# A change to a kernel

A Trainium2 kernel in Tile. Each change is traced through the code before it is run; then its result is given, and at the end why.

## The inputs

From the reference program:

~~~python
D_MODEL = 1024
BATCH = 1
SEQ = 512
DEPTH = 2
GRID_W = 64
CTX_LEN = 256
N_MIXERS = 2
N_ATTN_LAYERS = (DEPTH + 1) // 2
N_SSD_LAYERS = DEPTH // 2
EPS = 1e-6
HEAD_DIM = 64
N_HEADS = D_MODEL // HEAD_DIM
N_KV_HEADS = N_HEADS // 4
GQA_GROUP = N_HEADS // N_KV_HEADS
Q_DIM = N_HEADS * HEAD_DIM
KV_DIM = N_KV_HEADS * HEAD_DIM
QKV_DIM = Q_DIM + 2 * KV_DIM
Q_BLOCK = 128
ROPE_THETA = 10000.0
ROPE_AXIS_DIM = HEAD_DIM // 2
D_INNER = 2 * D_MODEL
SSM_HEAD_DIM = 64
N_SSM_HEADS = D_INNER // SSM_HEAD_DIM
N_SSM_GROUPS = 8
HEADS_PER_GROUP = N_SSM_HEADS // N_SSM_GROUPS
D_STATE = 128
D_CONV = 5
CHUNK = 128
GN = N_SSM_GROUPS * D_STATE
CONV_DIM = D_INNER + 2 * GN
SSD_IN_DIM = D_INNER + CONV_DIM + 2 * N_SSM_HEADS
D_FF = 2816
FFN_CONV = 3
kernel_name = "hybrid_gqa_ssd_prefix_dit_block"
~~~

The reference program's inputs, by name, type and shape:

~~~text
x: float32 [1, 512, 1024]
c: float32 [1, 1024]
ctx: float32 [1, 256, 1024]
c_ctx: float32 [1024]
ada_w: float32 [2, 1024, 6144]
ada_b: float32 [2, 6144]
norm_mix_w: float32 [2, 1024]
norm_ffn_w: float32 [2, 1024]
attn_w_qkv: float32 [1, 1024, 1536]
attn_q_norm: float32 [1, 64]
attn_k_norm: float32 [1, 64]
attn_w_o: float32 [1, 1024, 1024]
ssd_w_in: float32 [1, 1024, 6208]
ssd_conv_w: float32 [1, 5, 4096]
ssd_conv_b: float32 [1, 4096]
ssd_dt_bias_f: float32 [1, 8, 4]
ssd_dt_bias_b: float32 [1, 8, 4]
ssd_a_log_f: float32 [1, 8, 4]
ssd_a_log_b: float32 [1, 8, 4]
ssd_d: float32 [1, 8, 4]
ssd_norm_w: float32 [1, 2048]
ssd_w_out: float32 [1, 2048, 1024]
ffn_w_up: float32 [2, 1024, 5632]
ffn_conv_w: float32 [2, 3, 2816]
ffn_conv_b: float32 [2, 2816]
ffn_w_down: float32 [2, 2816, 1024]
~~~

## The kernel

This version passes the check below. Parts that the changes do not touch are left out, as marked.

~~~python
from contextlib import ExitStack
import numpy as np
import concourse.bass as bass
from concourse import mybir
P = 128
F32 = mybir.dt.float32
F32R = mybir.dt.float32r
AF = mybir.ActivationFunctionType
ALU = mybir.AluOpType
AX = mybir.AxisListType
PSUM = bass.MemoryType.PSUM
D = 1024
KT = D // P
L = 512
C = 256
T = L + C
HD = 64
NH = 16
NKV = 4
FF = 2816
NFT = FF // P
EPS = 1e-6
PC = {}
# ... lines 24 to 38 left out
for _i in range(2):
    for _t in range(3):
        _col(f"fw{_i}{_t}", NFT)
    _col(f"fb{_i}", NFT)
# ... lines 43 to 52 left out
class Ctx:
    pass
def t3(g, name, dt=F32, n=T):
    return g.t3p.tile([P, n], dt, tag="t3", bufs=g.n3, name=name)
def t4(g, name, dt=F32):
    return g.p.tile([P, 1024], dt, tag="t4", bufs=10, name=name)
def _r(ap):
    return ap.bitcast(F32)
def split(g, src, hi, lo, lo_engine="dve", pin=False):
    nc = g.nc
    keep = g.tc.keep_in_program_order if pin else lambda i: i
    cast = keep(nc.scalar.copy(hi, src))
    eng = nc.vector if lo_engine == "dve" else nc.gpsimd
    keep(eng.tensor_tensor(lo, src, _r(hi), ALU.subtract))
    return cast
def load_w(g, dram, lo_engine="dve", pin=False, after=None):
    st = t4(g, "wst")
    wh = t4(g, "wh", F32R)
    wl = t4(g, "wl", F32R)
    g.nc.sync.dma_start(st, dram)
    cast = split(g, st, wh, wl, lo_engine=lo_engine, pin=pin)
# ... lines 74 to 76 left out
def mm3(g, w, outs, first, last):
    wh, wl = w
    mm = g.nc.tensor.matmul
    for out, (ah, al) in outs:
        mm(out, wh, ah, start=first, stop=False)
# ... lines 82 to 84 left out
def ada(g, src, layer, chunks, m0, nm, big=True):
    nc = g.nc
    cols = nm * len(chunks) * P
    per = (1024 if big else T) // cols
    st = []
    for k0 in range(0, KT, per):
        n = min(per, KT - k0)
        t = t4(g, "wada") if big else t3(g, "wada")
        t = t[:, : n * cols]
        nc.sync.dma_start(t, src[:, k0 * cols : (k0 + n) * cols])
        st += [t[:, k * cols : (k + 1) * cols] for k in range(n)]
# ... lines 96 to 98 left out
    for k in range(KT):
        for j in range(4):
            nc.tensor.matmul(ps[32 * j : 32 * j + 32, 0:n], g.sc32[:, k, :], st[k][:, j * n : (j + 1) * n],
                             start=k == 0, stop=k == KT - 1)
    tr = g.t3p.tile([P, 512], F32, tag="t2", bufs=6, name="ada_tr")[:, 0:n]
    nc.vector.transpose(tr, ps[:, 0:n])
    yield BREAK
    tr = tr.rearrange("p (a m r) -> p a m r", a=len(chunks), r=32)
    for i, ch in reversed(list(enumerate(chunks))):
        modulation(g, tr[:, i, :, 0:2], layer, ch, m0, nm)
    yield BREAK
def modulation(g, ps, layer, ch, m0, nm, nv=2):
    nc = g.nc
    c0 = PC[f"adab{layer}"] + ch * KT + m0
    md = g.mod[layer][ch][:, m0 : m0 + nm, :nv]
    nc.vector.tensor_tensor(md, ps, g.par[:, c0 : c0 + nm].unsqueeze(2).broadcast_to([P, nm, nv]), ALU.add)
    if ch in (1, 4):
        n0 = PC[("nmix" if ch == 1 else "nffn") + str(layer)] + m0
        nc.vector.scalar_tensor_tensor(g.moda[layer][ch][:, m0 : m0 + nm, :nv], md, 1.0,
                                       g.par[:, n0 : n0 + nm].unsqueeze(2).broadcast_to([P, nm, nv]),
# ... lines 119 to 181 stand in the diff
        self.q, self.cool, self.left = [], {}, 0.0
    def add(self, gen):
        self.q.append(gen)
    def run(self, us):
        self.left = min(self.left, 0.0) + us
        self.cool = {g: n - 1 for g, n in self.cool.items() if n > 1}
        for g in list(self.q):
            while self.left > 0 and g not in self.cool:
                r = next(g, None)
                if r is None:
                    self.q.remove(g)
                    break
                if r is BREAK:
                    self.cool[g] = 3
                    self.left -= 1.0
                else:
                    self.left -= r
    def require(self, gen):
        for _ in gen:
            pass
        if gen in self.q:
            self.q.remove(gen)
    def drain(self):
        for g in self.q:
            for _ in g:
                pass
        self.q = []
def follow(g, bi):
    if g.last_act is not None:
        g.tc.add_manual_dep(bi.ins, g.last_act.ins.name, mybir.DependencyInfo(
            mybir.DependencyClass.NoSync, mybir.DependencyReason.DATA), reason="order of tables")
    g.last_act = bi
# ... lines 214 to 216 left out
def ln_exp(g):
    follow(g, g.nc.scalar.preload_act_table_set("natural_log_exp_and_others"))
def rstd_rows(g, sq, n, cols, width, name, bank):
# ... lines 220 to 225 left out
    for i, part in enumerate(sq):
        for t in range(nt):
            nc.tensor.matmul(ps[:, i * w + t * c : i * w + (t + 1) * c], part[:, t * P : (t + 1) * P], cols,
                             start=True, stop=True)
    small = lambda nm: g.p.tile([P, nt * c], F32, tag="rst", bufs=8, name=nm)
# ... lines 231 to 234 left out
    for f in ((lambda: nc.scalar.activation(y, a, AF.Ln)), (lambda: nc.scalar.activation(y, y, AF.Exp, scale=-0.5))):
        g.root = f()
        if g.tables:
            follow(g, g.root)
    nc.vector.tensor_tensor(u, y, a, ALU.mult)
    nc.vector.scalar_tensor_tensor(u, y, -0.5, u, ALU.mult, ALU.mult)
    if c == 1:
        nc.vector.scalar_tensor_tensor(a, u, 1.5, y, ALU.add, ALU.mult)
        root = lambda t: a[:, t : t + 1].broadcast_to([P, P])
    else:
        rb = t3(g, f"rb{name}", n=n)
        wide = lambda v: v.unsqueeze(2).broadcast_to([P, nt * c, P // c])
# ... lines 247 to 255 left out
def parts(x, a=0, b=1 << 30):
    x = x if isinstance(x, list) else [x]
    out, c = [], 0
    for ap in x:
        n = ap.shape[-1]
        lo, hi = max(a, c), min(b, c + n)
        if lo < hi:
            out.append((ap[:, lo - c : hi - c], lo - a, hi - a))
        c += n
    return out
def wide(g, m):
    return tuple(g.hb[:, (2 * m + i) * T : (2 * m + i + 1) * T] for i in range(2))
def both(g, m):
    return tuple(tuple(t[:, a:b] for t in wide(g, m)) for a, b in ((0, L), (L, T)))
def single(g, m):
    return tuple(g.hb[:, (2 * m + i) * L : (2 * m + i + 1) * L] for i in range(2))
def modulated(g, hl, x, rs, a, b, layer, ca, cb, v, m, pool=False, also=iter(())):
# ... lines 273 to 275 left out
    for ap, c0, c1 in parts(x[m], a, b):
        nc.vector.scalar_tensor_tensor(t[:, c0:c1], ap, g.moda[layer][ca][:, m, v : v + 1], rs[:, c0:c1],
                                       ALU.mult, ALU.mult)
    bias = g.mod[layer][cb][:, m, v : v + 1]
    hi, lo = (h[:, a:b] for h in hl)
    if pool:
        nc.scalar.activation(t, t, AF.Identity, bias=bias)
        nc.scalar.copy(hi, t)
        nc.gpsimd.tensor_tensor(lo, t, _r(hi), ALU.subtract)
        return
    nc.scalar.activation(hi, t, AF.Identity, bias=bias)
    next(also, None)
    nc.vector.scalar_tensor_tensor(lo, t, bias, _r(hi), ALU.add, ALU.subtract)
SEGS = {1: [(1, 0, C)], 0: [(0, 0, L // 2), (0, L // 2, L)]}
def ending(streams):
    return [s for i in reversed(range(len(streams))) for s in SEGS[i]]
def S(g, name):
    return g.ps.tile([P, 1024], F32, tag="S", bufs=2, name=name)
def Bank(g, name):
    return g.ps.tile([P, 512], F32, tag="B", bufs=4, name=name)
class Norm:
    def __init__(self, g, layer, ca, cb, streams, name):
        self.g, self.a, self.name, self.streams = g, (layer, ca, cb), name, streams
        self.h = list(zip(*(both(g, m) for m in range(KT)))) if len(streams) > 1 else [[single(g, m) for m in range(KT)]]
        self.acc = {}
    def sq(self, seg, x, m):
# ... lines 302 to 304 left out
        for ap, c0, c1 in parts(x[i][m], a, b):
            nc.scalar.activation(sq[:, c0:c1], ap, AF.Square)
# ... lines 307 to 313 left out
    def gen(self, seg, x, lag=2):
        i, a, b = seg
        g, nc, n = self.g, self.g.nc, b - a
        for _ in range(lag):
            yield
        rows = rstd_rows(g, self.acc[seg, 6], n, g.ones[:, :1], D, self.name, lambda nm: Bank(g, nm))
        next(rows)
        for _ in range(lag):
            yield
        rs = next(rows)[0][:, :n]
        for m in range(KT):
            modulated(g, self.h[i][m], x[i], rs, a, b, *self.a, self.streams[i][1], m,
                      pool=m in ((1, 4) if a else (1, 3, 5, 7)))
            yield
def gemm_in(g, tiles, h, off, segs):
    for run in segs:
        for ps, w in tiles:
            for k in range(KT):
                ks = slice(k * P, (k + 1) * P)
                mm3(g, (w[0][:, ks], w[1][:, ks]),
                    [(ps[:, off[i] + a : off[i] + b], tuple(t[:, a:b] for t in h[i][k])) for i, a, b in run],
# ... lines 335 to 341 left out
    for _ in gemm_in(g, tiles, norm.h, (0, L), [[s] for s in ends]):
        next(bg, None)
    for _ in bg:
        pass
    return [ps for ps, _ in tiles]
def attention(g, fill, X, late):
    nc, I = g.nc, g.I
# ... lines 349 to 352 left out
    for ch in (3, 4, 5):
        g.mod[1][ch] = g.p.tile([P, KT, 2], F32, name=f"mod1{ch}")
# ... lines 355 to 364 left out
    def slab_tile(name):
        if not spare:
            return t3(g, name, F32R)
        tag, bufs, n = spare.pop(0)
        return g.t3p.tile([P, n], F32R, tag=tag, bufs=bufs, name=name)[:, :W6]
    def slab():
        k = len(slabs)
        slabs.append(None)
        st = t4(g, "wst")[:, :W6]
# ... lines 374 to 395 left out
        for _ in range(n):
# ... lines 397 to 401 left out
    sums = [t3(g, "acc", n=L)]
# ... lines 403 to 450 left out
    for _ in loads[0]:
# ... lines 452 to 498 left out
    for _ in mods:
# ... lines 500 to 502 left out
    raw = [t3(g, f"raw{j}") for j in range(6)]
# ... lines 504 to 507 left out
    def values():
        for t in range(T // P):
            h, c0 = (hl, t * P) if t < 4 else (hc, t * P - L)
# ... lines 511 to 518 left out
    def normed(qs, gain, eng):
# ... lines 520 to 528 left out
        for r in rstd_rows(g, sq, T, g.blk, HD, "q", Bk):
            if r is not BREAK:
                pt, c0, c1 = r
# ... lines 532 to 547 left out
    def qproj(p):
        st = t4(g, "wst")
# ... lines 550 to 557 left out
        for h, c0, n in ((hc, L, C), (hl, 0, L)):
# ... lines 559 to 579 left out
    class Pair:
        def __init__(self, p):
            self.p, self.kv = p, p // 2
            self.todo = []
# ... lines 584 to 681 left out
    for gen in early:
        for _ in gen:
# ... lines 684 to 700 left out
    items = [adas.pop(0) if o == "a" else qproj(int(o)) for o in "4a567aaaaa"]
    tails = []
    def stream():
# ... lines 704 to 706 left out
        for i, it in enumerate(items):
# ... lines 708 to 713 left out
            else:
                next(it)
                tails.append([2, it])
                yield 1.95
    def spread(us):
        nonlocal owed
        for e in list(tails):
            e[0] -= 1
            if e[0] == 0:
                for _ in e[1]:
                    pass
                tails.remove(e)
        owed += us
        while owed > 0:
            r = next(side, None)
            if r is None:
                return
            owed -= r
    owed, side = 0.0, stream()
# ... lines 733 to 736 left out
    for i, _ in enumerate(vals):
# ... lines 738 to 743 left out
        if i == 16:
            next(side)
        if i == 36:
            next(items[0])
    for gen in (m, qgen[1], qgen[2]):
        for _ in gen:
            pass
    late_step = None
    for p in range(NH // 2):
        m = iter(())
        if p < 7:
            m = pairs[p + 1].maxima()
        for t, todo in enumerate(pairs[p].steps()):
# ... lines 757 to 760 left out
            if p < 6:
                if t in (0, 3, 4, 5):
                    next(prep[p])
                if t == 6:
                    for _ in prep[p]:
                        pass
# ... lines 767 to 770 left out
            if p == 6 and t < 5:
# ... lines 772 to 774 left out
                wos.append(load_w(g, I["w_o"][t * P : (t + 1) * P], after=exps[-1]))
# ... lines 776 to 784 left out
            if p == 6 and t < 3:
                spread(1.9)
                if t == 2:
                    for _ in side:
                        pass
                    for _, gen in tails:
                        for _ in gen:
                            pass
# ... lines 793 to 796 left out
def down(g, ws, acts, gate, streams, x, order, norm=None, ms=range(KT), side=iter(()), lead=False):
    nc = g.nc
    bg = iter(())
    def products(m, ps, ks):
        cols = slice(m * P, (m + 1) * P)
        for i, a, b, o in ps:
            for k in ks:
                wh, wl = ws[k]
                mm3(g, (wh[:, cols], wl[:, cols]), [(o, tuple(t[:, a:b] for t in acts[k][i]))],
                    k == 0, k == len(ws) - 1)
    tiles = lambda group: [(i, a, b, Bank(g, f"ps_d{i}")[:, : b - a]) for i, a, b in group]
    ready = {}
    for n, group in enumerate(order):
        for m in ms:
            if lead and n == 0:
                if m % 4 == 0:
                    for j in range(m, m + 4):
                        ready[j] = tiles(group)
                        products(j, ready[j], range(len(ws) - 1))
                ps = ready[m]
                products(m, ps, range(len(ws) - 1, len(ws)))
            else:
                ps = tiles(group)
                products(m, ps, range(len(ws)))
            for i, a, b, o in ps:
                for ap, c0, c1 in parts(x[i][m], a, b):
                    v = streams[i][1]
                    nc.vector.scalar_tensor_tensor(ap, o[:, c0:c1], gate[:, m, v : v + 1], ap, ALU.mult, ALU.add)
                if norm:
                    norm.sq((i, a, b), x, m)
            next(bg, None)
            next(side, None)
        if norm:
            for _ in bg:
                pass
            bg = norm.gen(group[0], x, 2)
    return bg
def ffn(g, layer, streams, x, h, first, nxt=None, side=iter(()), after=()):
    nc, I = g.nc, g.I
    ns = len(streams)
    tot = sum(n for n, _ in streams)
    off = [0, L]
    cw = [g.par[:, PC[f"fw{layer}{t}"] : PC[f"fw{layer}{t}"] + NFT] for t in range(3)]
    cb = g.par[:, PC[f"fb{layer}"] : PC[f"fb{layer}"] + NFT]
    whole = [[(i, 0, n) for i, (n, _) in enumerate(streams)]]
    def gemm(t):
        if t % NFT == 0:
            ps = first[t // NFT]
        else:
            w = load_w(g, I["wup"][layer, t], after=g.root if t % NFT == 1 else None)
            if t % NFT == 1:
                out = []
                for i in range(ns):
                    ps = Bank(g, "ps_up1")
                    for _ in gemm_in(g, [(ps, w)], h, (0, 0), [[s] for s in whole[0] if s[0] == i]):
                        pass
                    out.append((ps, [i]))
                return [(ps[:, : streams[i][0]], off[i], off[i] + streams[i][0], i) for ps, (i,) in out]
            ps = S(g, "ps_up")
            for _ in gemm_in(g, [(ps, w)], h, off, [[s] for s in whole[0]]):
                pass
# ... lines 858 to 864 stand in the diff
        pg = gemm(f)
        cv = t3(g, "cv", n=tot)
        w0, w1, w2 = (c[:, f : f + 1] for c in cw)
        for ps, a, b, _ in pg:
            nc.scalar.activation(cv[:, a:b], ps, AF.Identity, scale=w1, bias=cb[:, f : f + 1])
        for i in range(ns):
            a, b = off[i], off[i] + streams[i][0]
            ps, o = next((ps, o) for ps, o, e, j in pg if j in (None, i))
# ... lines 873 to 884 stand in the diff
        hls = hidden()
        for i in range(ns):
            split(g, hd[:, off[i] : off[i] + streams[i][0]], *hls[i])
        return hls
    half = tot // 2
    x_, y_ = slice(0, half), slice(half, tot)
    fast = FAST[layer]
    mats = [wide(g, k) if ns > 1 else h[0][k] for k in range(KT)]
    cut = lambda pairs, s: [tuple(t[:, s] for t in pair) for pair in pairs]
    K2 = KT // 2
    B = {"11": cut(mats[:K2], x_), "21": cut(mats[K2:], x_), "22": cut(mats[K2:], y_), "t": [[], [], [], []]}
    def sums_of_h():
        for k in range(K2):
            (ah, al), (bh, bl) = h[0][k], h[0][k + K2]
            a, b = t3(g, "ha", n=L), t3(g, "hb", n=L)
            for o, hi, lo in ((a, ah, al), (b, bh, bl)):
                nc.vector.tensor_tensor(o, _r(hi), _r(lo), ALU.add)
            t12, t34 = t3(g, "t12", n=L), t3(g, "t34", n=L)
            nc.vector.tensor_tensor(t12[:, x_], a[:, x_], a[:, y_], ALU.subtract)
            nc.vector.tensor_tensor(t34[:, x_], b[:, y_], a[:, y_], ALU.subtract)
            nc.vector.scalar_tensor_tensor(t12[:, y_], b[:, y_], -1.0, t12[:, x_], ALU.mult, ALU.subtract)
            nc.vector.scalar_tensor_tensor(t34[:, y_], t12[:, y_], -1.0, b[:, x_], ALU.mult, ALU.subtract)
            for i, t in enumerate((t12, t34)):
                pair = single(g, KT + k) if i else tuple(g.t3p.tile([P, L], F32R, tag="T", bufs=KT, name=nm)
                                                         for nm in ("th", "tl"))
                split(g, t, *pair)
                for j, c in enumerate((x_, y_)):
                    B["t"][2 * i + j].append(tuple(t[:, c] for t in pair))
            yield
# ... lines 914 to 921 stand in the diff
                    yield
            op(ax, ay, ax)
            op(ay, by, ay)
            yield
            op(bx, by, bx)
            op(by, ax, by)
            op(bx, bx, ax)
# ... lines 929 to 937 stand in the diff
            (xh, xl), (yh, yl) = (tuple(t[:, c] for t in mats[k]) for c in (x_, y_))
            t = t3(g, "ha")
            u, v = t[:, x_], t[:, y_]
            nc.vector.tensor_tensor(u, _r(xh), _r(yh), ALU.subtract)
            nc.vector.tensor_tensor(v, _r(xl), _r(yl), ALU.subtract)
# ... lines 943 to 960 stand in the diff
        a22 = g.t3p.tile([P, 1024], F32R, tag="wc", bufs=2, name="wh")
        split(g, st, a22[:, x], a22[:, y])
        w = {"11": cols(w[0], x), "12": cols(w[0], y), "22": (a22[:, x], a22[:, y]),
# ... lines 964 to 984 stand in the diff
        mm = nc.tensor.matmul
        wh, wl = w
        for k, (ah, al) in enumerate(moving):
            ks = slice(k * P, (k + 1) * P)
            for i, (u, v) in enumerate(((wh, ah), (wh, al), (wl, ah))):
                mm(out, u[:, ks], v, start=first and k == i == 0, stop=k == K2 - 1 and i == 2,
                   skip_group_check=not first)
    def up7(f, prev, last=False):
        w = quarters(f) if ns > 1 else weights7(f)
        ps = S(g, "ps_up")
        a, b, c = ps[:, :half], Bank(g, "ps_up2")[:, :half], ps[:, 512 : 512 + half]
        G, U = t3(g, "cg", n=tot), t3(g, "hd", n=tot)
        def second():
            product(b, w("12"), B["21"], True)
            nc.vector.tensor_tensor(U[:, x_], U[:, x_], b, ALU.add)
        def fourth():
            product(a, w("22"), B["t"][3], False)
            nc.scalar.activation(G[:, x_], a, AF.Identity, scale=-1.0)
        def third():
            product(c, w("s4"), B["22"], False)
            nc.vector.tensor_tensor(U[:, y_], U[:, y_], c, ALU.add)
        def taps():
            cv = t3(g, "cv", n=tot)
            w0, w1, w2 = (t[:, f : f + 1] for t in cw)
            nc.scalar.activation(cv, G, AF.Identity, scale=w1, bias=cb[:, f : f + 1])
            for i in range(ns):
                o, e = off[i], off[i] + streams[i][0]
                nc.vector.scalar_tensor_tensor(cv[:, o + 1 : e], G[:, o : e - 1], w0, cv[:, o + 1 : e], ALU.mult, ALU.add)
                nc.vector.scalar_tensor_tensor(cv[:, o : e - 1], G[:, o + 1 : e], w2, cv[:, o : e - 1], ALU.mult, ALU.add)
            follow(g, nc.scalar.activation(cv, cv, AF.Silu))
            return cv
        def finish(cv):
            nc.vector.tensor_tensor(U, U, cv, ALU.mult)
            acts[f] = hidden()
            for i, pair in enumerate(acts[f]):
                split(g, U[:, off[i] : off[i] + streams[i][0]], *pair)
        product(a, w("11"), B["11"], True)
        nc.scalar.copy(U[:, x_], a)
        product(c, w("s1"), B["t"][0], True)
        if not last:
            next(prev, None)
# ... lines 1026 to 1031 stand in the diff
        nc.scalar.copy(G[:, y_], a)
        nc.vector.scalar_tensor_tensor(G[:, y_], c, -1.0, G[:, y_], ALU.mult, ALU.subtract)
        if last:
            next(prev, None)
            fourth()
            cv = taps()
            second()
            third()
            finish(cv)
            return iter(())
        def tail():
            fourth()
            yield
            third()
            finish(taps())
            yield
# ... lines 1048 to 1054 stand in the diff
    def flush(fs, order, norm=None, after=None, side=side, lead=False):
        ws = [load_w(g, I["wdown"][layer, f * P : (f + 1) * P]) for f in fs]
        if after:
# ... lines 1058 to 1067 stand in the diff
            else:
                tail = up7(f, tail, last=bool(nxt) and f == NFT - 1)
                if nxt:
# ... lines 1071 to 1081 stand in the diff
        if not nxt and f == NFT - 1:
            flush(pend, whole, side=tail)
        pend = fs
    if nxt:
        side.finish()
        g.phn.close()
        g.t3p, g.n3 = g.phn.enter_context(g.tc.tile_pool(name="pn", bufs=1)), 18
        ln_exp(g)
    return flush(pend, [[s] for s in ending(streams)], nxt, after, lead=bool(nxt)), wf
def ssd(g, x, norm, wf, bg, close):
    nc, I, tc = g.nc, g.I, g.tc
    par = lambda name, j, rows=P: g.par[:rows, PC[name] + j : PC[name] + j + 1]
    h = norm.h
    ps_dt, ps_x0 = first_tiles(g, wf, norm, bg)
    ph = ExitStack()
    pool = lambda n, **k: ph.enter_context(tc.tile_pool(name=n, bufs=1, **k))
    dp = pool("dram", space=bass.MemoryType.DRAM)
    xd = dp.tile([D, L], F32, name="xd")
# ... lines 1100 to 1103 left out
    g.t3p, g.n3 = pool("pt"), 9
    TW = L + 2 + C
    t3 = lambda g, nm, dt=F32: g.t3p.tile([P, TW], dt, tag="t3", bufs=g.n3, name=nm)
    t2 = lambda nm, dt=F32, n=512: g.t3p.tile([P, n], dt, tag="t2", bufs=31, name=nm)
    small = lambda nm, shape: g.t3p.tile(shape, F32, name=nm)
    tok = lambda t: slice(t * P + (2 if t >= 4 else 0), (t + 1) * P + (2 if t >= 4 else 0))
    def gemm(w, streams):
        ps = S(g, "ps_in")
        for _ in gemm_in(g, [(ps, w)], h, (0, L), [[(i, 0, (L, C)[i])] for i in streams]):
            pass
# ... lines 1114 to 1117 left out
    follow(g, nc.scalar.activation(na, par("alog", 0), AF.Exp))
    nc.vector.tensor_scalar(na, na, -1.0, None, ALU.mult)
    TH = T // 2
    r64 = lambda nm: t3(g, nm)[:, :TH]
    e, u, d0, dt = r64("dte"), r64("dtu"), r64("dtd"), r64("dt")
    for i in range(2):
        hs, src = slice(i * H2, (i + 1) * H2), ps[i * H2 : (i + 1) * H2, i * TH : (i + 1) * TH]
        nc.scalar.activation(e[hs], src, AF.Abs, bias=par("dtb", 0)[hs])
        nc.scalar.activation(dt[hs], src, AF.Relu, bias=par("dtb", 0)[hs])
    follow(g, nc.scalar.activation(e, e, AF.Exp, scale=-1.0))
# ... lines 1128 to 1130 left out
    follow(g, nc.scalar.activation(lnu, u, AF.Ln))
# ... lines 1132 to 1141 left out
    for i in range(0, P, H2):
        f, b = slice(i, i + 32), slice(i + 32, i + 64)
        nc.vector.tensor_tensor_scan(acs[f], msk[f], la[f], 0.0, ALU.mult, ALU.add)
        nc.vector.tensor_tensor_scan(acs[b, ::-1], msk[b], la[b, ::-1], 0.0, ALU.mult, ALU.add)
    follow(g, nc.scalar.activation(la, acs, AF.Exp))
    ad, ead = dp.tile([H2, L], F32, name="ad"), dp.tile([H2, L], F32, name="ead")
    for dst, src in ((ad, acs), (ead, la)):
        nc.sync.dma_start(dst[:, :TH], src[:H2])
        nc.sync.dma_start(dst[:, TH:], src[H2:, : L - TH])
    raws = [small(f"raw{i}", [P, TW + 4]) for i in range(2)]
    for r in raws:
        for c0 in (0, L + 2, TW + 2):
            nc.vector.memset(r[:, c0 : c0 + 2], 0.0)
    raw_n = [0]
    late = []
    def conv(ps, j, both, cv):
        raw = raws[raw_n[0] % 2]
        raw_n[0] += 1
        n = TW if both else L
        nc.scalar.copy(raw[:, 2 : 2 + L], ps[:, :L])
        if both:
            nc.scalar.copy(raw[:, L + 4 : L + 4 + C], ps[:, L:T])
        nc.scalar.activation(cv, raw[:, 2 : 2 + n], AF.Identity, scale=par("sw2", j), bias=par("sb", j))
        for tap in (0, 1, 3, 4):
            i = nc.vector.scalar_tensor_tensor(cv, raw[:, tap : tap + n], par(f"sw{tap}", j), cv, ALU.mult, ALU.add)
            while late:
                g.tc.add_manual_dep(i.ins, late.pop().ins.name, mybir.DependencyInfo(
                    mybir.DependencyClass.NoSync, mybir.DependencyReason.DATA), reason="PSUM first")
        follow(g, nc.scalar.activation(cv, cv, AF.Silu))
        return cv
    class Group:
        pass
    def inproj(gi):
        G = Group()
        ld = lambda i: load_w(g, I["win"][6 * gi + i], after=g.root if gi == 0 and i <= 3 else None)
        G.x = []
        for j in range(2):
            ps = ps_x0 if gi == j == 0 else gemm(ld(j), (1, 0))
            G.x.append(conv(ps, 2 * gi + j, True, t3(g, "xf")))
            yield G
        for name, i, st in (("B", 2, (1, 0)), ("C", 3, (0,))):
            ps = gemm(ld(i), st)
# ... lines 1184 to 1187 left out
        for j in range(2):
            ps = gemm(ld(4 + j), (0,))
            z = t2("z")
            follow(g, nc.scalar.activation(z, ps[:, :L], AF.Silu))
            G.z.append(z)
# ... lines 1193 to 1196 left out
    def core(gi, G):
        xt = g.t3p.tile([P, nt, 256], F32, tag="xt", bufs=1, name="xt")
        for t0, t1 in ((0, 2), (2, 4), (4, nt)):
            pt = Bank(g, "ps_xt")
            for t in range(t0, t1):
                for j in range(2):
                    c0 = (t - t0) * 256 + j * P
                    nc.tensor.transpose(pt[:, c0 : c0 + P], G.x[j][:, tok(t)], g.ident)
# ... lines 1205 to 1207 left out
        for t0, t1 in ((0, 4), (4, nt)):
            pt = Bank(g, "ps_bt")
            for t in range(t0, t1):
                nc.tensor.transpose(pt[:, (t - t0) * P : (t - t0 + 1) * P], G.B[:, tok(t)], g.ident)
            nc.scalar.copy(Bt[:, t0 * P : t1 * P], pt[:, : (t1 - t0) * P])
        def weighted(d, t0, t1):
            w = t3(g, "xw")[:, : (t1 - t0) * 256].rearrange("p (t r q) -> p t r q", r=4, q=HD)
            h0 = d * 32 + 4 * gi
            nc.vector.tensor_tensor(w, xt[:, t0:t1].rearrange("p t (r q) -> p t r q", q=HD),
                                    dw[:, t0:t1, h0 : h0 + 4].unsqueeze(3).broadcast_to([P, t1 - t0, 4, HD]), ALU.mult)
            return {t: w[:, t - t0].rearrange("p r q -> p (r q)") for t in range(t0, t1)}
        st = []
        def state(i, xw):
# ... lines 1221 to 1229 left out
            else:
                nc.gpsimd.tensor_tensor(hn.rearrange("p (d r q) -> p d r q", d=2, r=4),
                                        st[-1].rearrange("p (d r q) -> p d r q", d=2, r=4),
                                        dec[:, i, :, 4 * gi : 4 * gi + 4].unsqueeze(3).broadcast_to([P, 2, 4, HD]),
                                        ALU.mult)
                nc.vector.tensor_tensor(hn, hn, ps, ALU.add)
            st.append(hn)
# ... lines 1237 to 1242 left out
        cb = t2("cb")
# ... lines 1244 to 1247 left out
        for r in range(4):
            hd = 4 * gi + r
# ... lines 1250 to 1272 left out
        for pr in range(2):
# ... lines 1274 to 1280 left out
            for d in range(2):
                po = Bank(g, "ps_yo")
                for c in range(4):
                    s = st[3 - c if d else c]
                    c0 = d * 256 + pr * P
# ... lines 1286 to 1309 left out
    for gi in range(8):
        i = -1
        for G in inproj(gi):
# ... lines 1313 to 1318 left out
            if gi == 0 and i == 3:
# ... lines 1320 to 1328 left out
                for d, row in ((0, P - 1), (1, 0)):
                    nc.tensor.matmul(pe[:, d * nt * 32 : (d + 1) * nt * 32], g.ident[:, row : row + 1].broadcast_to([P, P]),
# ... lines 1331 to 1334 left out
                for i, (tf, tb) in enumerate(steps):
                    follow(g, nc.scalar.activation(dec[:, i, 0], pev[:, 0, tf], AF.Exp))
                    follow(g, nc.scalar.activation(dec[:, i, 1], pev[:, 1, tb], AF.Exp))
                dw = small("dw", [P, nt, H2])
                for d in range(2):
                    hs = slice(d * 32, d * 32 + 32)
                    nc.vector.tensor_tensor(dw[:, :, hs], pev[:, d], acsT[:, :, hs], ALU.subtract)
                follow(g, nc.scalar.activation(dw, dw, AF.Exp))
                nc.vector.tensor_tensor(dw, dw, dtT, ALU.mult)
                for d, t in enumerate((4, 5)):
                    hs = slice(d * 32, d * 32 + 32)
# ... lines 1346 to 1357 left out
    def ysplit():
        j = len(ys)
        w = par("snw", j)
        hi, lo = single(g, j) if j < 12 else (t2("yh", F32R), t2("yl", F32R))
        nc.scalar.activation(hi, gated[j], AF.Identity, scale=w)
        nc.vector.scalar_tensor_tensor(lo, gated[j], w, _r(hi), ALU.mult, ALU.subtract)
        ys.append((hi, lo))
    gate = g.mod[1][2]
    rs = t2("rsy")
    def add_out(m, ps, a, b):
        t = t2("wot")
        nc.vector.scalar_tensor_tensor(t[:, a:b], ps, gate[:, m, 0:1], rs[:, a:b], ALU.mult, ALU.mult)
        for ap, c0, c1 in parts(xn[m], a, b):
            nc.vector.tensor_tensor(ap, ap, t[:, a + c0 : a + c1], ALU.add)
    po = [S(g, "ps_wo") for _ in range(2)]
    pm = [po[i // 2][:, (i % 2) * 512 : (i % 2) * 512 + L] for i in range(4)]
    def m_tile(m, ws, ps, a, b, ks, bg=iter(())):
        for k in ks:
            c0 = (k % 8) * P
            mm3(g, tuple(w[:, c0 : c0 + P] for w in ws[k // 8]), [(ps, tuple(t[:, a:b] for t in ys[k]))],
                k == 0, k == 15)
            if k % 2:
                next(bg, None)
    wm = lambda m, ii=range(2): [load_w(g, I["wout1"][m - 4, i]) for i in ii]
    for kp in range(8):
        if kp == 4:
            ws, ps = wm(4, (0,)), Bank(g, "ps_wo")
            m_tile(4, ws, ps, 0, L, range(2 * 4))
        w = load_w(g, I["wout0"][kp])
        if kp == 4:
            ws += wm(4, (1,))
        for kk in range(2):
            ysplit()
            k = 2 * kp + kk
            for i in range(4):
                c0 = kk * 512 + i * P
                mm3(g, (w[0][:, c0 : c0 + P], w[1][:, c0 : c0 + P]), [(pm[i], ys[k])], k == 0, k == 15)
        next(prev, None)
    ln_exp(g)
    norm = rstd_rows(g, acc[0], L, g.ones[:, :1], 2 * D, "y", lambda nm: Bank(g, nm))
    next(norm)
    m_tile(4, ws, ps, 0, L, range(2 * 4, 16))
# ... lines 1400 to 1402 left out
    nxt = Norm(g, 1, 4, 3, [(L, 0)], "f1")
    for m in range(4):
        for seg in SEGS[0]:
            nxt.sq(seg, [xn], m)
    for m in (4, 5):
        if m > 4:
            ws, ps = wm(m), Bank(g, "ps_wo")
            m_tile(m, ws, ps, 0, L, range(16))
        add_out(m, ps, 0, L)
        for seg in SEGS[0]:
            nxt.sq(seg, [xn], m)
    wt = [wm(m) for m in (6, 7)]
    wf = firsts(g, I["wup"][1, 0], I["wup"][1, NFT])
    bg = iter(())
    for seg in SEGS[0]:
        _, a, b = seg
        for m in (6, 7):
            ps = Bank(g, "ps_wo")[:, : b - a]
            m_tile(m, wt[m - 6], ps, a, b, range(16), bg)
            with g.tc.high_priority(400):
                add_out(m, ps, a, b)
                nxt.sq(seg, [xn], m)
        for _ in bg:
            pass
        bg = nxt.gen(seg, [xn], 2 if a == 0 else 4)
    first = first_tiles(g, wf, nxt, bg)
    ph.close()
    return [xn], nxt, first
def body(nc, tc, I, out, dbg=None):
    g = Ctx()
    g.nc, g.tc, g.I = nc, tc, I
    g.last_act, g.tables = None, False
    es = ExitStack()
    pool = g.pool = lambda n, st=es, **k: st.enter_context(tc.tile_pool(name=n, bufs=1, **k))
    g.const, g.p = pool("const"), pool("p")
    g.ps = g.t3p = None
    phx, pha = ExitStack(), ExitStack()
    X = pool("x", phx).tile([P, KT, T], F32, name="X")
    g.t3p, g.n3 = pool("pa", pha), 18
    g.dp = pool("adram", pha, space=bass.MemoryType.DRAM)
    g.ps = pool("ps", space=PSUM)
    cst = g.cst = g.const.tile([P, CST_COS], F32, name="cst")
    g.cs = g.t3p.tile([P, 2 * L], F32, name="cs")
    g.cos, g.sin = g.cs[:, :L], g.cs[:, L:]
    g.par = g.const.tile([P, NPAR], F32, name="par")
    for m in range(0, KT, 2):
        nc.sync.dma_start(X[:, m : m + 2, :L], I["xT"][m * P : (m + 2) * P].rearrange("(k p) t -> p k t", p=P))
    nc.sync.dma_start(g.par[:, :NEARLY], I["par"][:, :NEARLY])
# ... lines 1451 to 1466 left out
    for i in range(6):
        fill.add(ada(g, I["adaB"][i], 0, (2 + i // 2,), 4 * (i % 2), 4))
    streams = [(L, 0), (C, 1)]
    x = [[X[:, m, a:b] for m in range(KT)] for a, b in ((0, L), (L, T))]
    def project(fs, ws):
        for i in range(2):
            for m in range(KT):
                down(g, ws, [g.oT[f] for f in fs], g.mod[0][2], streams, x, [[(i, 0, streams[i][0])]], ms=[m])
                yield 3 * len(fs) * streams[i][0] / 2400
    def late(ws, fs):
        fill.add(project(fs, ws))
    g.silu = g.p.tile([P, 2 * KT], F32, name="silu")
    g.hb = g.p.tile([P, 24 * L], F32R, name="hb")
    attention(g, fill, X, late)
    fill.drain()
    g.tables = True
    nrm = Norm(g, 0, 4, 3, streams, "f0")
    ws = [load_w(g, I["w_o"][f * P : (f + 1) * P]) for f in ((0, 1, 2), (3, 4), (5, 6, 7))[-1]]
    wf = firsts(g, I["wup"][0, 0], I["wup"][0, NFT])
    bg = down(g, ws, [g.oT[f] for f in ((0, 1, 2), (3, 4), (5, 6, 7))[-1]], g.mod[0][2], streams, x, [[s] for s in ending(streams)], nrm)
# ... lines 1487 to 1493 stand in the diff
    def dump():
        for m in range(KT):
            for i in range(2):
                nc.sync.dma_start(out[m * P : (m + 1) * P, i * L : i * L + streams[i][0]], x[i][m])
        return g.phn.close(), phf.close(), phx.close(), es.close()
# ... lines 1499 to 1505 stand in the diff
        g.phn.close()
        phf.close()
        phx.close()
    x, nrm, first = ssd(g, x, nxt, wf, bg, close)
    phf = ExitStack()
    g.t3p, g.n3 = pool("pg", phf), 10
    g.t3p.tile([P, 16], F32, name="shift0")
    if not (dbg and dbg.get("stage") == 3):
        ffn(g, 1, [(L, 0)], x, nrm.h, first)
    for c0 in (0, C):
        for m in range(KT):
            nc.sync.dma_start(out[m * P : (m + 1) * P, c0 : c0 + C], x[0][m][:, c0 : c0 + C])
    phf.close()
    es.close()
def host(inputs):
    f = {k: np.asarray(v) for k, v in inputs.items()}
# ... lines 1522 to 1540 left out
    for nm, key in (("alog", "ssd_a_log"), ("dtb", "ssd_dt_bias")):
        par[:, PC[nm]] = np.tile(np.concatenate([f[key + "_f"][0].reshape(-1), f[key + "_b"][0].reshape(-1)]), 2)
    win = f["ssd_w_in"][0]
    wint = tilesM(win[:, :6144])
    order = np.array([[16 + 2 * i, 17 + 2 * i, 32 + i, 40 + i, 2 * i, 2 * i + 1] for i in range(8)]).reshape(-1)
    wdt = np.concatenate([win[:, 6144:], win[:, 6144:]], 1)
# ... lines 1547 to 1562 left out
    half = HD // 2
    inv = np.float32(10000.0) ** (-np.arange(0, half, 2, dtype=np.float32) / np.float32(half))
# ... lines 1565 to 1568 left out
    return {
        "cst": cst, "par": par,
        "xT": ct(f["x"][0].T), "ctxT": ct(f["ctx"][0].T),
        "adaA": ct(f["ada_w"][0][:, : 2 * D].reshape(KT, P, 2, KT, 4, 32).transpose(3, 1, 0, 4, 2, 5)).reshape(KT, P, 2 * D),
        "adaB": ct(f["ada_w"][0][:, 2 * D : 5 * D].reshape(KT, P, 6, 4, 4, 32).transpose(2, 1, 0, 4, 3, 5)).reshape(6, P, KT * 512),
        "adaT": ct(np.concatenate([f["ada_w"][0][:, 5 * D :].T, f["ada_w"][1].T])).reshape(7 * KT, P, D),
        "cflat": np.concatenate([f["c"][0], f["c_ctx"]])[None],
        "wslab": ct(wqk[:, :, slab].reshape(KT, P, 6 * P)),
        "wq": tilesM(wqkv[:, 4 * P : NH * HD]),
        "wv": ct(wqkv[:, nqk:].reshape(2, 4, P, 256).transpose(0, 2, 1, 3)).reshape(2, P, 1024),
        "w_o": f["attn_w_o"][0],
        "wup": np.stack([tilesM(f["ffn_w_up"][i]) for i in range(2)]),
        "wdown": f["ffn_w_down"],
        "win": wint[order],
        "wdt": tilesM(wdt)[0],
# ... lines 1584 to 1586 left out
def kernel(**inputs):
# ... lines 1588 to 1596 left out
    out = nc.dram_tensor("out_dram", (D, L), F32, kind="ExternalOutput").ap()
# ... lines 1598 to 1601 left out
~~~

## The check

Each version is built for the chip and then run in the instruction-level simulator with its race detector on. The run must end, and the outputs must be finite and agree with the reference within bounds. A version can fail by a data race, a semaphore race, a deadlock, NaN or inf, wrong values, a read of memory that it has not written, or a refusal by the build. The simulator fills memory that was never written with NaN and refuses most reads of bytes that still belong to an earlier tile. Tile gives a tile its slot at its first write; tiles of one tag take their slots in the order in which the code first writes them, while other ready work may be reordered; a deadlock over slots is found when the kernel is built. The race detector takes semaphore waits and drains, with what follows from them, as order. Queue order serves between TensorE's matmuls and transposes, except in the row-tile case below; on another engine it does not order a compute instruction's write after an earlier compute instruction's read, whatever the distance. It also counts as data races, when nothing orders them, two engines on one PSUM bank and 32-partition quadrant, reads included; two matmuls from different row tiles of one tiling mode into one bank and quadrant; and two Pool instructions in which different Q7 cores both read or both write the same 16 partitions, the cores being counted from each operand's start partition. A wait on an engine's compute instruction covers its earlier compute instructions. Most reads of SBUF or PSUM bytes last written under another tensor's name are refused, padding included.

## Change 1, to the kernel above

~~~diff
--- before.py
+++ after.py
@@ -119,63 +119,39 @@
                                        ALU.add, ALU.mult)
 def ada_dve(g):
     nc = g.nc
-    cb = g.t3p.tile([P, 2 * D], F32, name="cb")
-    nc.sync.dma_start(cb, g.I["cflat"].broadcast_to([P, 2 * D]))
-    follow(g, nc.scalar.activation(cb, cb, AF.Silu))
+    cb = g.t3p.tile([P, D], F32, name="cb"), raw(g, "cb")
+    for v in range(2):
+        nc.sync.dma_start(cb[v], g.I["cflat"][:, v * D : (v + 1) * D].broadcast_to([P, D]))
+        follow(g, nc.scalar.activation(cb[v], cb[v], AF.Silu))
     for layer, ch, nv in [(0, 5, 2)] + [(1, ch, 2 if ch < 2 else 1) for ch in range(6)]:
         md = g.mod[layer][ch]
         for m in range(KT):
             w = g.t3p.tile([P, D], F32, tag="wada", bufs=2, name="wada")
-            nc.sync.dma_start(w, g.I["adaT"][(ch + 1 if layer else 0) * KT + m])
+            (nc.sync if nv == 2 else nc.gpsimd).dma_start(w, g.I["adaT"][(ch + 1 if layer else 0) * KT + m])
             for v in range(nv):
                 junk = w if v == nv - 1 else g.tb[:, 12 * T - D :]
                 g.tc.keep_in_program_order(nc.vector.scalar_tensor_tensor(
-                    junk, w, 1.0, cb[:, v * D : (v + 1) * D], ALU.mult, ALU.mult, accum_out=md[:, m, v : v + 1]))
+                    junk, w, 1.0, cb[v], ALU.mult, ALU.mult, accum_out=md[:, m, v : v + 1]))
                 yield
         modulation(g, md[:, :, :nv], layer, ch, 0, KT, nv)
-        g.pairs_done = (layer, ch) == (1, 1) or getattr(g, "pairs_done", False)
-FAST = range(10, NFT), range(9, NFT)
-def block_sums(g):
-    nc = g.nc
-    x, y = slice(0, C), slice(C, 2 * C)
-    for layer, f in [(i, f) for i in range(2) for f in FAST[i]]:
-        w = g.I["wup"][layer]
-        ds = g.sums[layer, f] = tuple(g.wdp.tile([P, 1024], F32, name=f"d{j}_{layer}_{f}") for j in (1, 2))
-        for half in range(2):
-            part = lambda ap: ap.rearrange("p (b h c) -> p b h c", b=2, h=2)[:, :, half]
-            a, b = (g.t3p.tile([P, 2 * C], F32, tag="ws", bufs=4, name="wsum") for _ in range(2))
-            two = lambda t: t.rearrange("p (b c) -> p b c", b=2)
-            nc.gpsimd.dma_start(two(a), part(w[NFT + f]))
-            nc.gpsimd.dma_start(two(b), part(w[f]))
-            yield
-            add = lambda o, u, v: nc.gpsimd.tensor_tensor(o, u, v, ALU.add)
-            add(b[:, y], b[:, x], b[:, y])
-            add(b[:, x], a[:, x], b[:, x])
-            add(a[:, x], a[:, x], b[:, y])
-            add(a[:, y], a[:, y], a[:, x])
-            nc.gpsimd.dma_start(part(ds[0]), two(b))
-            nc.gpsimd.dma_start(part(ds[1]), two(a))
-            yield
+        g.pairs_done = (layer, ch) == (1, 1) or g.pairs_done
+FAST = range(9, NFT), range(7, NFT)
+def raw(g, name):
+    return g.t3p.tile([P, 1024], F32, tag="raw", bufs=4, name=name)
 class Background:
-    def __init__(self, often, sums):
-        self.often, self.sums, self.t, self.i = often, sums, None, 0
+    def __init__(self, g, often):
+        self.g, self.often, self.t, self.i = g, often, iter(()), 0
     def __iter__(self):
         return self
     def __next__(self):
         i, self.i = self.i, self.i + 1
-        end = object()
         if i < 50 or i % 2 == 0:
-            if next(self.often, end) is end:
-                self.often = iter(())
-        if self.t and next(self.t, end) is end:
-            self.t = None
-        n = i % 3 == 0 if self.t else i % 4 != 3 if i > 60 else 1
-        for _ in range(n):
-            next(self.sums, None)
+            next(self.often, None)
+        for _ in range(2 if self.g.pairs_done else 1):
+            next(self.t, None)
     def finish(self):
-        for gen in (self.often, self.sums):
-            for _ in gen:
-                pass
+        for _ in self.often:
+            pass
 BREAK = object()
 class Fill:
     def __init__(self):
@@ -858,7 +834,7 @@
         return [(ps[:, :tot], 0, tot, None)]
     def hidden():
         gap = 48 * (ns - 1)
-        pair = [g.t3p.tile([P, (tot + gap + 63) // 64 * 64], F32R, tag="hd", bufs=8 if nxt else 9, name=nm)
+        pair = [g.t3p.tile([P, (tot + gap + 63) // 64 * 64], F32R, tag="hd", bufs=6 if nxt else 9, name=nm)
                 for nm in ("hdh", "hdl")]
         return [tuple(t[:, off[i] + i * gap : off[i] + streams[i][0] + i * gap] for t in pair) for i in range(ns)]
     def up(f):
@@ -873,12 +849,13 @@
             nc.vector.scalar_tensor_tensor(cv[:, a + 1 : b], ps[:, a - o : b - o - 1], w0, cv[:, a + 1 : b], ALU.mult, ALU.add)
             nc.vector.scalar_tensor_tensor(cv[:, a : b - 1], ps[:, a - o + 1 : b - o], w2, cv[:, a : b - 1], ALU.mult, ALU.add)
         follow(g, nc.scalar.activation(cv, cv, AF.Silu))
-        some = (2, 2, 2, 3)[f] if ns > 1 and f < 4 else 1
+        some = (3, 3, 3, 3, 1, 3)[f] if ns > 1 and f < 6 else 1
         for _ in range(some):
             next(side, None)
         pu = gemm(NFT + f)
         for _ in range(some):
             next(side, None)
+        ahead(f + 1)
         hd = t3(g, "hd", n=tot)
         for ps, a, b, _ in pu:
             nc.vector.tensor_tensor(hd[:, a:b], cv[:, a:b], ps, ALU.mult)
@@ -914,8 +891,10 @@
     def sums_of_both():
         op = lambda o, u, v, f=ALU.subtract: nc.gpsimd.tensor_tensor(o, u, v, f)
         for k in range(K2):
+            while k and not g.pairs_done:
+                yield
             (ah, al), (bh, bl) = mats[k], mats[k + K2]
-            ax, ay, bx, by = (g.t3p.tile([P, 2 * C], F32, tag="ws", bufs=4, name="tsum")[:, :half] for _ in range(4))
+            (ax, ay), (bx, by) = ((t[:, :half], t[:, half:tot]) for t in (raw(g, "tsum") for _ in range(2)))
             for o, hi, lo, c in ((ax, ah, al, x_), (ay, ah, al, y_), (by, bh, bl, y_), (bx, bh, bl, x_)):
                 op(o, _r(hi[:, c]), _r(lo[:, c]), ALU.add)
                 if c == y_:
@@ -929,9 +908,10 @@
             for i, src in enumerate((by, ay, bx)):
                 c0 = (3 * k + i) * tot
                 assert c0 + tot <= 12 * T - D or g.pairs_done
-                t = tuple(g.tb[:, c0 + j * half : c0 + (j + 1) * half] for j in range(2))
-                split(g, src, *t, lo_engine="pool")
-                B["t"][i + 1].append(t)
+                hi, lo = (g.tb[:, c0 + j * half : c0 + (j + 1) * half] for j in range(2))
+                nc.gpsimd.tensor_copy(hi, src)
+                op(lo, src, _r(hi))
+                B["t"][i + 1].append((hi, lo))
                 yield
     def last_sums():
         for k in range(K2):
@@ -943,18 +923,32 @@
             nc.vector.tensor_tensor(u, u, v, ALU.add)
             split(g, u, yh, yl)
             B["t"][0].append((yh, yl))
+    sums = {}
+    def ahead(f):
+        if f not in fast:
+            return
+        x, y = slice(0, 512), slice(512, 1024)
+        a, b = (raw(g, "raw") if ns > 1 else t4(g, "raw") for _ in range(2))
+        nc.gpsimd.dma_start(b, I["wup"][layer, f])
+        nc.gpsimd.dma_start(a, I["wup"][layer, NFT + f])
+        add = lambda o, u, v: nc.gpsimd.tensor_tensor(o, u, v, ALU.add)
+        add(b[:, y], b[:, x], b[:, y])
+        add(b[:, x], a[:, x], b[:, x])
+        add(a[:, x], a[:, x], b[:, y])
+        add(a[:, y], a[:, y], a[:, x])
+        sums[f] = b, a
     def weights7(f):
         x, y = slice(0, 512), slice(512, 1024)
         cols = lambda w, s: tuple(t[:, s] for t in w)
         w = []
         if f == fast[0]:
             g.t3p.tile([P, 16], F32, name="shift")
-        d1, d2 = g.sums[layer, f]
-        for tag, bufs, src in (("wa", 8, I["wup"][layer, NFT + f]), ("wa", 8, d1), ("wb", 4, d2)):
-            st = t4(g, "wst")
-            nc.sync.dma_start(st, src)
+        for tag, bufs, src in (("wa", 8, None), ("wa", 8, sums[f][0]), ("wb", 4, sums[f][1])):
+            if src is None:
+                src = t4(g, "wst")
+                nc.sync.dma_start(src, I["wup"][layer, NFT + f])
             pair = tuple(g.t3p.tile([P, 1024], F32R, tag=tag, bufs=bufs, name=nm) for nm in ("wh", "wl"))
-            split(g, st, *pair)
+            split(g, src, *pair)
             w.append(pair)
         st = t4(g, "wst")[:, x]
         nc.sync.dma_start(st, I["wup"][layer, f, :, 512:])
@@ -964,21 +958,23 @@
              "s1": cols(w[1], y), "s3": cols(w[1], x), "s2": cols(w[2], x), "s4": cols(w[2], y)}
         return lambda name: w[name]
     def quarters(f):
-        d1, d2 = g.sums[layer, f]
-        up_, gt_ = I["wup"][layer, NFT + f], I["wup"][layer, f]
-        src = {"11": (up_, 0), "12": (up_, 1), "22": (gt_, 1), "s3": (d1, 0), "s1": (d1, 1), "s2": (d2, 0), "s4": (d2, 1)}
+        d1, d2 = sums.pop(f)
         made = {}
         def quarter(name):
             if name not in made:
-                names = next(ns_ for ns_ in (("11", "s1"), ("22", "s4"), ("s2", "12"), ("s3",)) if name in ns_)
-                st = t4(g, "wst")
-                for j, nm in enumerate(names):
-                    d, i = src[nm]
-                    nc.sync.dma_start(st[:, 512 * j : 512 * j + 512], d[:, 512 * i : 512 * i + 512])
-                for j, nm in enumerate(names):
-                    t = t4(g, "wq", F32R)
-                    made[nm] = t[:, :512], t[:, 512:]
-                    split(g, st[:, 512 * j : 512 * j + 512], *made[nm])
+                if name == "11":
+                    st = t4(g, "wst")
+                    nc.sync.dma_start(st, I["wup"][layer, NFT + f])
+                    made["1"] = st
+                elif name == "22":
+                    st = t4(g, "wst")[:, :512]
+                    nc.sync.dma_start(st, I["wup"][layer, f, :, 512:])
+                src = {"11": lambda: st[:, :512], "12": lambda: made["1"][:, 512:], "22": lambda: st,
+                       "s3": lambda: d1[:, :512], "s1": lambda: d1[:, 512:],
+                       "s2": lambda: d2[:, :512], "s4": lambda: d2[:, 512:]}[name]()
+                t = t4(g, "wq", F32R)
+                made[name] = t[:, :512], t[:, 512:]
+                split(g, src, *made[name])
             return made[name]
         return quarter
     def product(out, w, moving, first):
@@ -1026,6 +1022,7 @@
         product(a, w("s2"), B["t"][1], False)
         nc.scalar.copy(U[:, y_], a)
         next(prev, None)
+        ahead(f + 1)
         if not last:
             second()
         product(a, w("s3"), B["t"][2], False)
@@ -1048,7 +1045,7 @@
         return tail()
     gate = g.mod[layer][5]
     segs, f = [], 0
-    for n in [3] + [2] * 8 + [3] if nxt else [2] * 11:
+    for n in [2] * 9 + [1, 3] if nxt else [2] * 11:
         segs.append(range(f, f + n))
         f += n
     acts, pend, wf = {}, None, []
@@ -1058,10 +1055,10 @@
             wf.extend(firsts(g, *after))
         return down(g, ws, [acts.pop(f) for f in fs], gate, streams, x, order, norm, side=side, lead=lead)
     tail = iter(())
-    sums = sums_of_h()
+    tsums = sums_of_h()
     for fs in segs:
         for j, f in enumerate(fs):
-            if nxt and f == 5:
+            if nxt and f == 4:
                 side.t = sums_of_both()
             if f not in fast:
                 acts[f] = up(f)
@@ -1071,11 +1068,11 @@
                     for _ in range(2):
                         next(side)
             if not nxt and 0 < f < 5:
-                next(sums)
+                next(tsums)
             if nxt and f == fast[0] - 1:
-                for _ in side.t or ():
+                assert g.pairs_done
+                for _ in side.t:
                     pass
-                side.t = None
                 last_sums()
             if j == 0 and pend and (nxt or f < NFT - 2):
                 flush(pend, whole)
@@ -1487,7 +1484,7 @@
     first = first_tiles(g, wf, nrm, bg)
     pha.close()
     phf = ExitStack()
-    g.wdp, g.sums = pool("wd", space=bass.MemoryType.DRAM), {}
+    g.pairs_done = False
     g.t3p, g.n3 = pool("pf", phf), 6
     g.phn = ExitStack()
     g.tb = pool("pt7", g.phn).tile([P, 12 * T], F32R, name="tb")
@@ -1499,7 +1496,7 @@
     if dbg and dbg.get("stage") == 1:
         return dump()
     nxt = Norm(g, 1, 1, 0, streams, "s")
-    bg, wf = ffn(g, 0, streams, x, nrm.h, first, nxt, Background(ada_dve(g), block_sums(g)), (I["wdt"], I["win"][0]))
+    bg, wf = ffn(g, 0, streams, x, nrm.h, first, nxt, Background(g, ada_dve(g)), (I["wdt"], I["win"][0]))
     if dbg and dbg.get("stage") == 2:
         return dump()
     def close():
~~~

### Trace

1. The diff, hunk by hunk.
- `ada_dve`: `cb` becomes a [P,1024] tile plus one tile of new tag "raw" (4 slots of 4 KiB); `wada` loads go to the Pool queue when nv is 1.
- `block_sums` and its DRAM pool go; `FAST` starts at 9 and 7; `Background` keeps `often` and `t`.
- `hidden`: tag "hd" 8 to 6 slots in layer 0. `up`: new `some`, plus `ahead(f + 1)`.
- `sums_of_both`: "raw" replaces "ws", a wait on `pairs_done`, and the split is done on Pool.
- New `ahead`; `weights7` and `quarters` read its tiles.
- `up7` calls `ahead(f + 1)`; segments become `[2] * 9 + [1, 3]`; `side.t` starts at f = 4; an assert appears at f = 8.
- `body`: `g.pairs_done = False`; new `Background` arguments.

2. `cb`. Could a half be unwritten or misread? Each v loads `cflat[:, v*D:(v+1)*D]` into a whole [P,1024] tile, and Silu works in place. With v = 0 and 1 the stt reads `cb[v]`, the same values as the old slices. With nv = 1 only `cb[0]` is read. The last use of `cb[1]` is (1,1), after which its raw slot can be released. The `wada` load is F32 to F32, so Pool's queue merely carries a plain DMA.

3. Does `assert g.pairs_done` hold when f = 8? The generator yields 16 times for each of (0,5), (1,0), (1,1), 48 in all; the flag is set on call 49. `Background` advances `often` on every call while i < 50. Calls before the check: `up` f = 0..3 make 6 each (24), f = 4 makes 2, f = 5 makes 6, f = 6, 7, 8 make 2 each: 38. Flushes at f = 2, 4, 6 call `next(side, None)` once for each of 8 m: 24. The total is 62, at least 49. The flush at f = 8 is printed after the assert and is not needed. The assert holds, and `while k and not g.pairs_done: yield` ends before the drain `for _ in side.t`.

4. Tag "raw", 4 slots: can first writes deadlock? Early: `cb[1]` takes 1, k = 0 of `sums_of_both` takes 2, so 3. k = 1 waits for `pairs_done`, by which time every use of `cb[1]` has been emitted. `ahead(9)` is issued in `up(8)`, after call 62. It takes 2 with at most one k's 2 tiles in flight, so 4. If a yield falls between the first writes of one k's two tiles, the order is tsum, raw, raw, tsum, still 4.

5. Later trips of "raw". `up7(f)` pops f's two tiles. The s4 split sits in `third`, run from the tail in `up7(f+1)`. There the sequence is 11, s1, `next(prev)` (fourth, "22"), s2, `next(prev)` (third, "s4"), then `ahead(f + 2)`. So f's tiles have their last reader before f+2's are first written: f+1's 2 plus f+2's 2 make 4. At f = 9 `prev` is `iter(())`. At f = 21 `ahead(22)` returns because 22 is not in `fast`, and f = 20's s4 comes through `next(prev)` in the `last` branch. The count closes.

6. Tag "hd", 6 slots, two per f. Up to f = 8: f = 0, 1, 2 hold 6, then `flush` of (0,1) frees 4; f = 3, 4 bring it to 6, and so on; f = 8 holds 6, 7, 8. In the fast part finish(f) runs inside `up7(f+1)`: at f = 10, acts 8 and 9 are live, 4 tiles, then flushed. At the end (16,17) are flushed at f = 18, then (18) at f = 19, after acts[18] was made by the tail in `up7(19)`. Then 19, 20, 21 fill exactly 6. The segment sum is 18 + 1 + 3 = 22. Segment (18) gives `len(ws) - 1` = 0, so k = 0 is both first and last, a legal one-member group.

7. `ahead` arithmetic against `block_sums`. The old `part`/`two` views put columns 0:512 of w in x and 512:1024 in y, one half at a time; the new slices do so at full width. The four adds are the same in the same order, `b` to d1 and `a` to d2. In `quarters` s3 = d1[:, :512], s1 = d1[:, 512:], s2 = d2[:, :512], s4 = d2[:, 512:], as in the old `src`. Each raw tile is wholly written by its DMA before an add. Consecutive Pool ops all start at partition 0, so each core meets its own partitions, and Tile adds the semaphores for DMA to Pool.

8. `quarters` closures. `st` is bound only in branches "11" and "22"; only the lambda of `name` is called, so no unbound read. "12" needs `made["1"]`: "11" is always asked first in `up7`. The "11" staging t4 tile lives until the "12" split, at `second()`; even at f = 21, where it comes after `fourth`, the intermediate t4 tiles free themselves through matmuls already emitted. One long holder out of 10 slots is no cycle.

9. Layer 1. `up(6)` calls `ahead(7)` with two t4 tiles. Flushing (4,5) adds 6 t4 tiles, so 8 of 10, then `weights7(7)` reads the raws at its start, before `ahead(8)`. The staging tile for the `None` source is loaded before its split. `sums_of_h` advances at f = 1..4, before 7, and writes `single(g, KT + k)` and "T", not h, so `up(5)` and `up(6)` read intact h.

10. Layer 0 operands. Is h spoiled early? `last_sums` rewrites y halves of mats[0..3] after `up(8)`, the last plain GEMM; B "11", "21", "22" do not name those halves. `g.tb`: k = 0 ends at 3*768 = 2304, below 8192 where junk is written; k = 3, i = 1 ends at 8448, after `pairs_done`. The assert covers it, and Tile orders the DVE junk against Pool's write.

11. Pool split: `nc.gpsimd.tensor_copy(hi, src)` then `op(lo, src, _r(hi))`. Both operands are SBUF, legal for Pool. The output dtype is F32R, as Pool's `lo` already was. `lo` is computed from the stored hi, so hi + lo follows src whatever the rounding, given that the copy rounds into F32R; the Trainium skill does not say how that copy rounds. This is the one residual doubt, for precision only.

12. Space in pool "pf", in bytes: cb -4096, ws -8192, raw +16384, hd -2*3328 = -6656. The sum is -2560, so it shrinks. Layer 1 adds no tag. `side.finish()` drains `often` before `phn` closes and `g.t3p` is replaced; `side.t` was emptied at f = 8.

13. Weighing. No slot count exceeds its tag, the assert has 13 calls to spare, the sums match the old ones, and every new read has an earlier writer under its own name. The riskiest access is `ahead`'s first write into "raw" while f's tiles are held; it closes with `next(prev, None)` placed just before `ahead(f + 1)`. The forecast is a pass, with the Pool copy to F32R and unprinted lines as the remaining risk.

Verdict before the run: it passes the check (chance of passing: 85 in 100).

### Result

The version passed the check.

## Why change 1 passed

A near version read memory that it had not written, or went out of bounds:

~~~text
RuntimeError: Attempt to read data for sbuf tensor mod05_95 (id: 18) accessed memory that's uninitialized
~~~

From that version to this one:

~~~diff
--- before.py
+++ after.py
@@ -136,5 +136,5 @@
         modulation(g, md[:, :, :nv], layer, ch, 0, KT, nv)
         g.pairs_done = (layer, ch) == (1, 1) or g.pairs_done
-FAST = range(10, NFT), range(7, NFT)
+FAST = range(9, NFT), range(7, NFT)
 def raw(g, name):
     return g.t3p.tile([P, 1024], F32, tag="raw", bufs=4, name=name)
@@ -850,5 +850,5 @@
             nc.vector.scalar_tensor_tensor(cv[:, a : b - 1], ps[:, a - o + 1 : b - o], w2, cv[:, a : b - 1], ALU.mult, ALU.add)
         follow(g, nc.scalar.activation(cv, cv, AF.Silu))
-        some = (2, 2, 2, 3)[f] if ns > 1 and f < 4 else 1
+        some = (3, 3, 3, 3, 1, 3)[f] if ns > 1 and f < 6 else 1
         for _ in range(some):
             next(side, None)
@@ -1046,5 +1046,5 @@
     gate = g.mod[layer][5]
     segs, f = [], 0
-    for n in [1] + [2] * 9 + [3] if nxt else [2] * 11:
+    for n in [2] * 9 + [1, 3] if nxt else [2] * 11:
         segs.append(range(f, f + n))
         f += n
~~~

The first read of layer 0's gate is where it could most easily have broken. `down` reads `gate[:, m, v : v + 1]`, which is `g.mod[0][5]`, and that is filled only as `side` is advanced. `ada_dve` yields 16 times for (0, 5), once per m and v; the 17th call runs `modulation`, which adds the bias. So 17 calls must come before the first flush.

In this version the segments start (0,1), (2,3), so the first flush follows `up(2)`. The tuple starting `(3, 3, 3` gives 6 calls per `up`, hence 18. The kernel before the change also had 18, with a first segment of 3 and flush after `up(3)`: 4 + 4 + 4 + 6.

The near version's first segment was 1. Its flush followed `up(1)` after 8 calls, and `down` adds one call per m. At m = 7 only 15 had been made, and `accum_out` for m = 7, v = 1 is written by call 16. `mod05` in the message is that tile; the exact column is likely, since the message does not name it. The order of Python calls decides this, from the code; Tile cannot order a read after a write not yet issued. Keeping the new segments with the old tuple would give 12 calls: m = 0 to 4 would read the gate without bias, finite but wrong (not run).

On a chip. No chip run of this version is shown, and a pass in the simulator leaves that open.

The trace in hindsight. The forecast was right. Step 3 came closest: it counted `side` calls, 24 for `up` f = 0..3 and 62 in all, but only against `pairs_done`. No step counted them against the first flush's read of the layer 0 gate, where the margin is one call (18 against 17), so step 13's riskiest access was not the tightest place. The pass settles step 11's doubt about the Pool copy into F32R for the simulator's bounds only, and steps 4 to 6's slot counts as far as the build goes. The left-out lines caused no failure.

To carry over. When a change re-cuts segments whose flush reads a tile filled by a background generator, count the generator's calls before the first flush against those needed to write every column and apply its bias.
